# A change to a kernel

A Trainium2 kernel in raw Bass. Each change is traced through the code before it is run; then its result is given, and at the end why.

## The inputs

From the reference program:

~~~python
D_MODEL = 1024
BATCH = 1
SEQ = 1024
DEPTH = 1
D_RNN = 512
N_RNN_BLOCKS = 8
RNN_BLOCK = D_RNN // N_RNN_BLOCKS
CONV_WIDTH = 4
LRU_C = 8.0
N_HEADS = 8
HEAD_DIM = 64
D_ATTN = N_HEADS * HEAD_DIM
N_IDX_HEADS = 8
IDX_DIM = 64
MAX_TOPK = 256
Q_BLOCK = 128
D_MIX = D_RNN + D_ATTN
SPLITS = (D_RNN, D_RNN, D_ATTN, HEAD_DIM, HEAD_DIM, D_ATTN, N_IDX_HEADS * IDX_DIM, IDX_DIM, N_IDX_HEADS)
D_IN = sum(SPLITS)
EPS = 1e-6
kernel_name = "hymba_rglru_dsa_adaln_block"
_drawn_inputs = setup_inputs
def setup_inputs(seed: int = 0) -> dict:
    key = jax.random.key(seed)
    ks = jax.random.split(key, 16)
    f32 = jnp.float32
    x = jax.random.normal(ks[0], (BATCH, SEQ, D_MODEL), f32)
    c = jax.random.normal(ks[1], (BATCH, D_MODEL), f32)
    norm_g = 1.0 + 0.02 * jax.random.normal(ks[2], (DEPTH, D_MODEL), f32)
    ada_w = jax.random.normal(ks[3], (DEPTH, D_MODEL, 3 * D_MODEL), f32) * (0.5 * D_MODEL ** -0.5)
    ada_b = 0.02 * jax.random.normal(ks[4], (DEPTH, 3 * D_MODEL), f32)
    w_in = jax.random.normal(ks[5], (DEPTH, D_MODEL, D_IN), f32) * (D_MODEL ** -0.5)
    conv_w = jax.random.normal(ks[6], (DEPTH, CONV_WIDTH, D_RNN), f32) * (CONV_WIDTH ** -0.5)
    conv_b = 0.02 * jax.random.normal(ks[7], (DEPTH, D_RNN), f32)
    lru_wx = jax.random.normal(ks[8], (DEPTH, N_RNN_BLOCKS, RNN_BLOCK, RNN_BLOCK), f32) * (RNN_BLOCK ** -0.5)
    lru_bx = 0.02 * jax.random.normal(ks[9], (DEPTH, D_RNN), f32)
    lru_wa = jax.random.normal(ks[10], (DEPTH, N_RNN_BLOCKS, RNN_BLOCK, RNN_BLOCK), f32) * (RNN_BLOCK ** -0.5)
    lru_ba = 0.02 * jax.random.normal(ks[11], (DEPTH, D_RNN), f32)
    a_c = jax.random.uniform(ks[12], (DEPTH, D_RNN), f32, 0.9, 0.999)
    a0 = a_c ** (1.0 / LRU_C)
    lru_a = jnp.log(a0) - jnp.log1p(-a0)
    w_out = jax.random.normal(ks[13], (DEPTH, D_MIX, D_MODEL), f32) * (D_MIX ** -0.5)
    final_g = 1.0 + 0.02 * jax.random.normal(ks[14], (D_MODEL,), f32)
    return {"x": x, "c": c, "norm_g": norm_g, "ada_w": ada_w, "ada_b": ada_b, "w_in": w_in,
            "conv_w": conv_w, "conv_b": conv_b, "lru_wx": lru_wx, "lru_bx": lru_bx,
            "lru_wa": lru_wa, "lru_ba": lru_ba, "lru_a": lru_a, "w_out": w_out, "final_g": final_g}
def setup_inputs(seed=0):
    import zlib
    import numpy as np
    out = dict(_drawn_inputs(seed))
    spreads = {}
    factors = {'norm_g': 8.0, 'conv_b': 3.405, 'lru_bx': 39.484, 'lru_ba': 41.867, 'final_g': 8.875}
    for name, (base, spread) in spreads.items():
        noise = np.random.default_rng([zlib.crc32(name.encode()), seed]).standard_normal(out[name].shape)
        drawn = base * np.exp(spread * noise) if base else spread * noise
        out[name] = __import__('jax').numpy.asarray(drawn.astype(out[name].dtype))
    for name, factor in factors.items():
        out[name] = (out[name] * factor).astype(out[name].dtype)
    return out
~~~

## The kernel

This version passes the check below. Parts that the changes do not touch are left out, as marked.

~~~python
from contextlib import ExitStack
import concourse.bass as bass
from concourse import mybir
F32 = mybir.dt.float32
F32R = mybir.dt.float32r
BF16 = mybir.dt.bfloat16
F16 = mybir.dt.float16
I32 = mybir.dt.int32
P = 128
S = 1024
D = 1024
KC = D // P
NT = S // P
HALF = 512
HD = 64
NH = 8
D_RNN = 512
CT = D_RNN // P
CONV = 4
LRU_C = 8.0
TOPK = 256
EPS = 1e-6
BIG = 3.0e38
MOD_GROUPS = [(0, KC // 2), (KC // 2, KC)]
SEARCH_BITS = 31
COL = dict(xr=0, gr=512, q=1024, kv=1536, ga=1664, qi=2176, kiwi=2688)
D_IN = 2760
TILES = [("kiwi", 0, 72)] + [("qi", p, P) for p in range(4)]
# ... lines 29 to 31 left out
NJ = len(TILES)
J = {(kind, n): j for j, (kind, n, _) in enumerate(TILES)}
STEPS = {j: 1 if t[0] == "gate" else KC for j, t in enumerate(TILES)}
SLAB = {}
# ... lines 36 to 38 left out
SLAB_TILE = {w: j for j, w in SLAB.items()}
NW = len(SLAB)
SLAB_BUF = {w: w if w < 4 else (w - 1) % 3 for w in range(NW)}
SLAB_PREV = {w: max([v for v in range(w) if SLAB_BUF[v] == SLAB_BUF[w]], default=None) for w in range(NW)}
FIRST = 3
PROJ_PAIR = {j: j if j < FIRST else (j + 1) % 2 for j in range(NJ)}
PROJ_PREV = {j: max([i for i in range(j) if PROJ_PAIR[i] == PROJ_PAIR[j]], default=None) for j in range(NJ)}
PICK = [7, 6, 5, 4, 3, 2]
ACT_COLS = 3
PAIRS = ((7, 2), (6, 3), (5, 4))
UNITS = [(i, h) for h in range(NH) for a, b in PAIRS for i in (a, b)]
def keys_of(i):
    return (i + 1) * P
SCORE_OFF = {i: sum(keys_of(t) for t in range(2, i)) for i in range(2, NT)}
BIAS_OFF = {i: sum(keys_of(t) for t in range(i)) for i in range(NT)}
RAW_KINDS = ("kiwi", "qi", "kv", "q")
RAW_USE = [j for j, t in enumerate(TILES) if t[0] in RAW_KINDS]
EVAC = {j: n for n, j in enumerate(j for j, t in enumerate(TILES) if t[0] not in ("xr", "gr"))}
QS = [j for j in RAW_USE if TILES[j][0] in ("qi", "q")]
ATT = [1, 0, 4, 7, 6, 5, 3, 2]
LAG_T = 2
LAG_PV = LAG_T + 2
LAG_O = LAG_T + 3
LAG_Y = LAG_T + 10
LAG_OUT = LAG_T + 12
LAST_STEP = 64 + LAG_OUT
MASK_ORDER = (3, 4, 5, 0, 1, 2)
CMP_AT = {0: 4, 1: 5, 2: 0, 3: 1, 4: 2}
TIE_AT = {2: (3, 4), 3: (5,), 4: (0,), 5: (1,), 6: (2,)}
FLIP_AT = {3 + n: c for n, c in enumerate(MASK_ORDER)}
RANK_AT = {4 + n: c for n, c in enumerate(MASK_ORDER)}
BIAS_AT = {5 + n: c for n, c in enumerate(MASK_ORDER)}
WO_START = 10
OUT_START = 20
PIECES = {g: [2 * (g - OUT_START), 2 * (g - OUT_START) + 1] for g in range(OUT_START, 2 * OUT_START - LAG_OUT)}
PIECES.update({g: [g - LAG_OUT] for g in range(2 * OUT_START - LAG_OUT, LAST_STEP)})
PIECES.update({LAST_STEP - 8 + n: [56 + o] for n, o in enumerate((0, 1, 4, 5, 2, 3, 6, 7))})
HEAD_UNITS = 2 * len(PICK)
FIRST_US = dict(PE=32.0, ACT=61.0, DVE=62.0, POOL=44.0, SP=44.0)
FIRST_STEP_US = (3.7, 0.06, 0.7)
EVAC_LAG = 2.5
SPLIT_US = 3.9
COUNT_A_US = (1.38, 1.27, 1.16)
COUNT_US = (0.98, 0.84, 0.71)
OWN_US = 0.45
UPDATE_US = 0.48
UPDATE_LAG = 0.8
TABLE = {"silu": "silu", "sig": "sigmoid", "decay": "sigmoid", "root": "sqrt"}
def stages():
    work = {}
    def add(engine, event, us, rank, *after):
        work[event] = (engine, us, rank, [a if isinstance(a[0], tuple) else (a, 0.1) for a in after])
    raw_use = [j for j, t in enumerate(TILES) if t[0] in RAW_KINDS]
    stacks = [j for j, t in enumerate(TILES) if t[0] in ("qi", "q")]
    for j, (kind, n, _) in enumerate(TILES):
# ... lines 94 to 107 left out
        if kind not in ("xr", "gr"):
            need = [done] + (rnn_free[-1:] if kind in RAW_KINDS else [])
            if kind in RAW_KINDS and raw_use.index(j):
                need.append(("after", raw_use[raw_use.index(j) - 1]))
            if kind == "qi" and stacks.index(j):
                need.append(("stack", stacks[stacks.index(j) - 1]))
            if (kind, n) == ("q", 0):
                need += [("vtr",), ("after", J["gate", 0])]
# ... lines 116 to 120 left out
            need = [("evac", j)]
            if kind in ("qi", "q") and stacks.index(j):
                need.append(("stack", stacks[stacks.index(j) - 1]))
            if kind == "gate":
                need.append(("gateb",))
# ... lines 126 to 199 left out
    add("DVE", ("own_thr",), 0.3, 0, ("own", SEARCH_BITS - 1))
    add("ACT", ("cmp", MASK_ORDER[0]), 1.0, 5, ("own_thr",))
    free = dict(FIRST_US)
    end = {}
# ... lines 204 to 237 left out
ORDER = stages()
SLOT, PAIR, BEFORE = {}, {}, {}
# ... lines 240 to 244 left out
XT_BANK = [u % 4 if u < KC else 2 + u % 4 for u in range(2 * KC)]
IDX_SLOTS = max(SLOT["idx", u] for u in range(len(UNITS))) + 1
def pt_ring():
    uses = {}
    for g in range(LAST_STEP + 1):
        if g >= LAG_Y and (g - LAG_Y) % 8 == 0 and (g - LAG_Y) // 8 < NT:
            uses["Y", (g - LAG_Y) // 8, 0] = len(uses)
        if LAG_T <= g < 64 + LAG_T:
            i = ATT[(g - LAG_T) // 8]
            for b in range((keys_of(i) + HALF - 1) // HALF):
                uses["T", g - LAG_T, b] = len(uses)
    return uses
PT_USE = pt_ring()
def use_t(use):
    return sum(what == "T" and u < use for (what, n, b), u in PT_USE.items())
def last_t(g):
    return max(u for (what, n, b), u in PT_USE.items() if what == "T" and n == g)
PT_BY_USE = {u: key for key, u in PT_USE.items()}
def layer_kernel(nc, x, small, ada_w, ada_b, w_tiles, lru_wx, lru_wa, w_out, final_g, out):
    ALU = mybir.AluOpType
    ACT = mybir.ActivationFunctionType
    X = mybir.AxisListType.X
    with ExitStack() as ctx:
        def sem(name):
            return ctx.enter_context(nc.semaphore(name))
# ... lines 270 to 272 left out
        def region(size):
            at = free[0]
            free[0] += size
            assert free[0] <= end, (free[0], end)
            return at
        def sb(name, at, shape, dt=F32):
            t = nc.alloc_sbuf_tensor_at(name, shape, dt, offset=at)
            return t
        R_H = region(65536)
        ada = [[sb(f"ada{k}_{n}", R_H + 32768 * (k // 4) + 16384 * n + 4096 * (k % 4), [P, 2, D // 2]) for n in range(2)] for k in range(KC)]
        h_hi = sb("h_hi", R_H, [P, KC, S], F32R)
        h_lo = sb("h_lo", R_H + 32768, [P, KC, S], F32R)
        wo_hi = sb("wo_hi", R_H, [P, KC, D], F32R)
        wo_raw = sb("wo_raw", R_H + 32768, [P, KC, D])
        wo_lo = sb("wo_lo", R_H + 32768, [P, KC, D], F32R)
        R_W = region(24576)
        w_raw = [sb(f"w_raw{b}", R_W + 4096 * b, [P, KC, P]) for b in range(3)]
        w_lo = [sb(f"w_lo{b}", R_W + 4096 * b, [P, KC, P], F32R) for b in range(3)]
        w_hi = [sb(f"w_hi{b}", R_W + 12288 + 4096 * b, [P, KC, P], F32R) for b in range(3)]
        prob = [sb(f"prob{b}", R_W + 4096 * b, [P, S]) for b in range(2)]
        prob_early = sb("prob_early", R_W + 2048, [P, keys_of(1)])
        pt_hi = sb("pt_hi", R_W + 8192, [P, NT, 2, P], F32R)
        pt_lo = sb("pt_lo", R_W + 16384, [P, NT, 2, P], F32R)
        R_Q = region(32768)
        x_sb = sb("x_sb", R_Q, [P, NT, D])
        qs = sb("qs", R_Q, [P, NH, S], F32R)
        w_raw.append(sb("w_raw3", R_Q + 6 * 4096, [P, KC, P]))
        w_lo.append(sb("w_lo3", R_Q + 6 * 4096, [P, KC, P], F32R))
        w_hi.append(sb("w_hi3", R_Q + 7 * 4096, [P, KC, P], F32R))
        R_K = region(8192)
        key_hi = sb("key_hi", R_K, [P, S], F32R)
        key_lo = sb("key_lo", R_K + 4096, [P, S], F32R)
        R_V = region(4096)
        lru_w = sb("lru_w", R_V, [P, 2, CT, P])
        v_pair = sb("v_pair", R_V, [P, NT, P], F32R)
        R_S = region(4 * sum(keys_of(i) for i in range(2, NT)))
        score_sb = sb("score_sb", R_S, [P, sum(keys_of(i) for i in range(2, NT))])
        tie = {}
        for i in range(2, NT):
            tie[i] = sb(f"tie{i}", R_S + 4 * SCORE_OFF[i], [P, keys_of(i)], BF16)
        R_B = region(2 * sum(keys_of(i) for i in range(NT)))
        bias_sb = sb("bias_sb", R_B, [P, sum(keys_of(i) for i in range(NT))], BF16)
        acc = sb("acc", R_B, [P, 2 * D])
        relu_sb = [sb(f"relu{b}", R_B + 4096 * b, [P, S]) for b in range(2)]
        junk = {i: bias_sb[:, BIAS_OFF[i]:BIAS_OFF[i] + keys_of(i)] for i in range(NT)}
        R_R = region(12288)
        raw = sb("raw", R_R, [P, S])
        half_hi = sb("half_hi", R_R + 4096, [P, S], F32R)
        half_lo = sb("half_lo", R_R + 8192, [P, S], F32R)
        gate_b = sb("gate_b", R_R + 4096, [P, D])
        v_raw = sb("v_raw", R_R + 8192, [P, NT, HD])
        tri = sb("tri", R_R, [P, S], BF16)
        tie_t = [sb("tie_t0", R_R + 2048, [P, S], BF16), sb("tie_t1", R_W + 5120, [P, S], BF16)]
        x_res = [sb("x_res0", R_R, [P, D]), sb("x_res1", R_S, [P, D])]
        yr_hi = [sb(f"yr_hi{b}", R_S + 4096 + 2048 * b, [P, CT, P], F32R) for b in range(2)]
        pv_sb = [sb(f"pv{b}", R_R + 4096 + 1024 * b, [P, 2, P]) for b in range(2)]
        o_sb = sb("o_sb", R_R + 6144, [P, NH * HD])
        prob_late = sb("prob_late", R_S + 12288, [P, S])
        sq_junk = sb("sq_junk", R_S + 16384, [P, HALF], BF16)[:, :]
        at = (R_R + 8192, R_S + 8192)
        ya_hi = [sb(f"ya_hi{b}", at[b], [P, 4, P], F32R) for b in range(2)]
        ya_raw = [sb(f"ya_raw{b}", at[b] + 2048, [P, 4, P]) for b in range(2)]
        ya_lo = [sb(f"ya_lo{b}", at[b] + 2048, [P, 4, P], F32R) for b in range(2)]
        R_YR = region(16384)
        R_GA = region(16384)
        xt = sb("xt", R_YR, [P, KC, S])
        ada_g = sb("ada_g", R_YR, [P, KC, D])
        yr = sb("yr", R_YR, [P, CT, S])
        yr_lo = sb("yr_lo", R_YR, [P, CT, S], F32R)
        ga = sb("ga", R_GA, [P, 4, S])
        R_G = region(4096)
        rnn = {}
        for n, name in enumerate(("gr0", "xc", "th", "gr1")):
            rnn[name] = sb("rnn_" + name, R_GA + 4096 * n, [P, S])
        for n, name in enumerate(("gx", "a", "s")):
            rnn[name] = sb("rnn_" + name, R_R + 4096 * n, [P, S])
        gate_bc = sb("gate_bc", R_G, [P, D])
        gate_acc = sb("gate_acc", R_G, [P, D])
        q_free = sb("q_free", R_Q, [P, NH, S])
        fg_bc = q_free[:, :, 0:P]
        yg = [q_free[:, 4 * n:4 * n + 4, P:2 * P] for n in range(2)]
        ident = sb("ident", region(512), [P, P])
        fold = sb("fold", region(256), [P, HD])
        ident_b = sb("ident_b", region(256), [P, P], BF16)
        sm = sb("sm", region(256), [P, 64])
        tinies = sb("tinies", region(896), [P, 224])
        used = [0]
        def tiny(n, dt=F32):
            used[0] += n
            assert used[0] <= 224
            t = tinies[:, used[0] - n:used[0]]
            return t if dt == F32 else t.bitcast(dt)
        c_act = tiny(KC)
# ... lines 366 to 388 left out
        pairs = [ctx.enter_context(nc.psum_tensor(f"pair{b}", [P, 2 * HALF], F32)) for b in range(4)]
# ... lines 390 to 392 left out
        rank_banks = (psum[5], psum[7])
        own_miss = psum[7][:, 0:len(PICK) - ACT_COLS].bitcast(I32)
        low, carry = (psum[7][:, ACT_COLS * n:ACT_COLS * (n + 1)].bitcast(I32) for n in (2, 3))
        small_in = sem("small_in")
# ... lines 397 to 465 left out
        bias_ok = sem("bias_ok")
# ... lines 467 to 476 left out
        t_ps = sem("t_ps")
# ... lines 478 to 489 left out
        x1_ok = sem("x1_ok")
        x1_last = sem("x1_last")
        xres_in = [sem(f"xres_in{b}") for b in range(2)]
        sq1_ok = sem("sq1_ok")
# ... lines 494 to 498 left out
        def bank(b, w=HALF):
            return psum[b][:, 0:w]
        def prob_of(g):
            return (prob[0], prob[1], prob_late if g >= 16 else prob_early)[g % 3]
        def out_bank(ti, half):
            return bank(3) if ti < NT - 1 else bank(4 + half)
        def f32(ap):
            return ap.bitcast(F32)
        def slab_use(w):
            return sum(SLAB_BUF[v] == SLAB_BUF[w] for v in range(w + 1))
        block = ctx.enter_context(nc.Block())
        @block.sync
        def _(sp):
            def load_slab(w):
                kind, n, width = TILES[SLAB_TILE[w]]
                c0 = COL[kind] + n * P
                if w == FIRST:
                    sp.wait_ge(xt_ps, 2 * KC)
                if SLAB_PREV[w] is not None:
                    sp.wait_ge(proj_done, SLAB_TILE[SLAB_PREV[w]] + 1)
                src = w_tiles[:, KC * c0:KC * (c0 + width)].rearrange("p (k c) -> p k c", k=KC)
                sp.dma_start(w_raw[SLAB_BUF[w]][:, :, 0:width], src).then_inc(w_in_s[SLAB_BUF[w]], 16)
            sp.dma_start(sm[:, :], small).then_inc(small_in, 16)
            def load_x(t):
                sp.dma_start(x_sb[:, t, :], x[t * P:(t + 1) * P, :]).then_inc(x_in[t], 16)
            def load_ada(k, n):
                src = ada_w[k * P:(k + 1) * P, 0:2 * D].rearrange("p (b m) -> p b m", b=2)
                sp.dma_start(ada[k][n][:, :, :], src[:, :, n * (D // 2):(n + 1) * (D // 2)]).then_inc(ada_in[k][n], 16)
# ... lines 527 to 545 left out
            for o in ORDER["SP"]:
                if o[0] == "load":
                    load_slab(o[1])
                if o[0] == "stack":
# ... lines 550 to 552 left out
                    else:
                        sp.wait_ge(halves_ok, RAW_USE.index(o[1]) + 1)
                    if kind in ("kiwi", "kv"):
                        s = keyi_dup if kind == "kiwi" else key_dup
                        sp.dma_start(f32(key_hi[64:128, :]), f32(key_hi[0:64, :])).then_inc(s, 16)
                        sp.dma_start(f32(key_lo[64:128, :]), f32(key_lo[0:64, :])).then_inc(s, 16)
                    else:
# ... lines 560 to 562 left out
                        if kind == "qi":
                            sp.wait_ge(halves_ok, RAW_USE.index(o[1]) + 1)
                        for dst, src in ((qs[64:128, even, :], half_lo[0:64, :]), (qs[0:64, odd, :], half_lo[64:128, :])):
                            sp.dma_start(f32(dst), f32(src)).then_inc(stacked, 16)
# ... lines 567 to 575 left out
            for m in range(KC):
                sp.dma_start(wo_raw[:, m, :], w_out[m * P:(m + 1) * P, :]).then_inc(wo_in[m], 16)
            sp.wait_ge(bias_ok, len(PICK))
            sp.wait_ge(halves_ok, len(RAW_USE))
            sp.wait_ge(evac_done, len(EVAC))
            for ti in range(2):
                sp.dma_start(x_res[ti][:, :], x[ATT[ti] * P:(ATT[ti] + 1) * P, :]).then_inc(xres_in[ti], 16)
            sp.wait_ge(att_ps, 16)
            sp.dma_start(fg_bc, final_g.rearrange("(a c q) -> a c q", a=1, q=P).partition_broadcast(P)).then_inc(fg_in, 16)
            for ti, i in enumerate(ATT):
                if ti == NT - 1:
                    for half in range(2):
                        t = slice(half * HALF, (half + 1) * HALF)
                        sp.wait_ge(last_ok, half + 1)
                        sp.dma_start(out[i * P:(i + 1) * P, t], x_res[ti % 2][:, t]).then_inc(out_dma, 16)
                    break
                sp.wait_ge(fin_ok, ti + 1)
                sp.dma_start(out[i * P:(i + 1) * P, :], x_res[ti % 2][:, :]).then_inc(out_dma, 16)
                if ti + 2 < NT:
                    nxt = ATT[ti + 2]
                    sp.wait_ge(out_dma, 16 * (ti + 1))
                    sp.dma_start(x_res[ti % 2][:, :], x[nxt * P:(nxt + 1) * P, :]).then_inc(xres_in[ti % 2], 16)
            sp.wait_ge(out_dma, 16 * (NT + 1))
        @block.gpsimd
        def _(pool):
            chained = [0]
            def link(ins):
                chained[0] += 1
                ins.then_inc(pool_c, 1)
                pool.wait_ge(pool_c, chained[0])
# ... lines 606 to 612 left out
            def root(t):
                pool.wait_ge(sq_ok, t + 1)
                link(nc.gpsimd.tensor_scalar(ss[:, t:t + 1], ss[:, t:t + 1], 1.0 / D, EPS, ALU.mult, ALU.add))
                nc.gpsimd.tensor_tensor(rstd[:, t:t + 1], ss[:, t:t + 1], n_half[:, :], ALU.pow).then_inc(rstd_ok, 1)
            def split_slab(w):
                pool.wait_ge(w_in_s[SLAB_BUF[w]], 16 * slab_use(w))
                width = TILES[SLAB_TILE[w]][2]
                if SLAB_PREV[w] is not None:
                    pool.wait_ge(proj_done, SLAB_TILE[SLAB_PREV[w]] + 1)
                src, hi, lo = (t[SLAB_BUF[w]][:, :, 0:width] for t in (w_raw, w_hi, w_lo))
                link(nc.gpsimd.tensor_scalar(hi, src, 1.0, 0.0, ALU.mult, ALU.add))
                nc.gpsimd.tensor_tensor(lo[:, 0:4, :], src[:, 0:4, :], f32(hi)[:, 0:4, :], ALU.subtract)
                nc.gpsimd.tensor_tensor(lo[:, 4:8, :], src[:, 4:8, :], f32(hi)[:, 4:8, :], ALU.subtract).then_inc(w_split, 1)
            def causal(i):
                d = score_sb[:, SCORE_OFF[i] + i * P:SCORE_OFF[i] + keys_of(i)]
                nc.gpsimd.affine_select(out=d, in_=d, compare_op=ALU.is_ge, fill=-BIG, base=0,
                                        pattern=[[-1, P]], channel_multiplier=1).then_inc(masked, 1)
# ... lines 630 to 694 left out
            def split_yr(ti):
                i = ATT[ti]
                pool.wait_ge(yr_hi_ok, ti + 1)
                t = slice(i * P, (i + 1) * P)
                nc.gpsimd.tensor_tensor(yr_lo[:, :, t], yr[:, :, t], f32(yr_hi[ti % 2][:, :, :]), ALU.subtract).then_inc(yr_ok, 1)
# ... lines 700 to 702 left out
            for ti in range(NT):
                if ti < NT - 1:
                    pool.wait_ge(xres_in[ti % 2], 16 * (ti // 2 + 1))
                    for half in range(2):
                        pool.wait_ge(y_ok, 2 * ti + half + 1)
                        xs = x_res[ti % 2][:, half * HALF:(half + 1) * HALF].rearrange("p (c q) -> p c q", q=P)
                        nc.gpsimd.tensor_tensor(xs, yg[half], xs, ALU.add).then_inc(x1_ok, 1)
                if ti + 2 < NT:
                    split_yr(ti + 2)
                pool.wait_ge(sq1_ok, 2 * (ti + 1))
                link(nc.gpsimd.tensor_tensor(ssq[:, 2:3], ssq[:, 0:1], ssq[:, 1:2], ALU.add))
                link(nc.gpsimd.tensor_scalar(ssq[:, 2:3], ssq[:, 2:3], 1.0 / D, EPS, ALU.mult, ALU.add))
                nc.gpsimd.tensor_tensor(ssq[:, 3:4], ssq[:, 2:3], n_half[:, :], ALU.pow).then_inc(rstd1_ok, 1)
                if ti < NT - 1:
                    pool.wait_ge(scaled, ti + 1)
                    xs = x_res[ti % 2][:, :].rearrange("p (c q) -> p c q", q=P)
                    nc.gpsimd.tensor_tensor(xs, xs, fg_bc, ALU.mult).then_inc(fin_ok, 1)
        @block.scalar
        def _(act):
# ... lines 722 to 725 left out
            def square(t):
                act.wait_ge(x_in[t], 16)
                if t >= 2:
                    act.wait_ge(sq_ok, t - 1)
                nc.scalar.activation((raw, gate_b)[t % 2][:, :], x_sb[:, t, :], ACT.Square, accum_out=ss[:, t:t + 1]).then_inc(sq_ok, 1)
            def copy_xt(u):
                half, k = divmod(u, KC)
                act.wait_ge(xt_ps, u + 1)
                nc.scalar.activation(xt[:, k, half * HALF:(half + 1) * HALF], bank(XT_BANK[u]), ACT.Copy).then_inc(xt_act, 1)
            def modulate(k):
                act.wait_ge(mod_ok, k // (KC // 2) + 1)
                act.wait_ge(xt_act, KC + k + 1)
                shift, scale = mod[:, k:k + 1], mod[:, 8 + k:9 + k]
                nc.scalar.activation(h_hi[:, k, :], xt[:, k, :], ACT.Identity, bias=shift, scale=scale).then_inc(h_hi_ok, 1)
                act.wait_ge(h_hi_ok, k + 1)
                nc.scalar.activation(xt[:, k, :], xt[:, k, :], ACT.Identity, bias=shift, scale=scale).then_inc(h_full, 1)
# ... lines 742 to 753 left out
            def evacuate(j):
# ... lines 755 to 771 left out
                if kind == "qi" and n:
                    act.wait_ge(stacked, 64 * QS.index(j))
                dst = gate_bc if kind == "gate" else raw
                if kind == "kv":
# ... lines 776 to 789 left out
            def search(it, c):
                if it:
                    act.wait_ge(cand_a, ACT_COLS * (it - 1) + c + 1)
                elif c == 0:
                    act.wait_ge(prep_ok, 1)
                    act.wait_ge(signed, ACT_COLS)
                i = PICK[c]
                nc.scalar.activation(junk[i], score_sb[:, SCORE_OFF[i]:SCORE_OFF[i] + keys_of(i)], ACT.Sign,
                                     bias=cand[:, c:c + 1], scale=-1.0, accum_out=cnt[:, c:c + 1]).then_inc(count_a, 1)
            def compare(c):
                i = PICK[c]
                n = keys_of(i)
                t = bias_sb[:, BIAS_OFF[i]:BIAS_OFF[i] + n]
                nc.scalar.activation(t, score_sb[:, SCORE_OFF[i]:SCORE_OFF[i] + n], ACT.Sign, bias=neg_thr[:, c:c + 1],
                                     scale=sign[:, c:c + 1], accum_out=cnt[:, c:c + 1]).then_inc(compared, 1)
            relus = 0
            for o in ORDER["ACT"]:
# ... lines 807 to 846 left out
                if o[0] == "sign":
                    act.wait_ge(sign_ok, 1)
                    for c in range(ACT_COLS):
                        i = PICK[c]
                        sc = score_sb[:, SCORE_OFF[i]:SCORE_OFF[i] + keys_of(i)]
                        nc.scalar.activation(sc, sc, ACT.Copy, scale=sign[:, c:c + 1]).then_inc(signed, 1)
# ... lines 853 to 862 left out
            def yr_half(ti):
                i = ATT[ti]
                if ti >= 2:
                    act.wait_ge(out_ps, 2 * (ti - 1))
                nc.scalar.activation(yr_hi[ti % 2][:, :, :], yr[:, :, i * P:(i + 1) * P], ACT.Copy).then_inc(yr_hi_ok, 1)
            act.wait_ge(rnn_done, CT)
            for g in range(LAST_STEP + 1):
                if g == OUT_START - 4:
                    act.wait_ge(bias_ok, len(PICK))
                    yr_half(0)
                    yr_half(1)
# ... lines 874 to 883 left out
                if LAG_T <= g < 64 + LAG_T:
                    i = ATT[(g - LAG_T) // 8]
                    pair, hh = divmod(g - LAG_T, 2)
                    if hh == 0 and pair:
# ... lines 888 to 894 left out
                if g < 64:
                    i = ATT[g // 8]
                    n = keys_of(i)
                    act.wait_ge(att_min, g + 1)
# ... lines 899 to 906 left out
                if g in FLIP_AT:
                    k = MASK_ORDER.index(FLIP_AT[g])
                    n = keys_of(PICK[FLIP_AT[g]])
                    act.wait_ge(flip_ps, k + 1)
                    if k >= 2:
                        act.wait_ge(rank_ps, k - 1)
                    nc.scalar.activation(tie_t[k % 2][:, 0:n], flipped[:, 0:n], ACT.Copy).then_inc(flip_ok, 1)
                for o in PIECES.get(g - 1, ()):
                    if o % 8 == 7 and o // 8 < NT - 1:
                        ti = o // 8
                        act.wait_ge(rstd1_ok, ti + 1)
                        nc.scalar.activation(x_res[ti % 2][:, :], x_res[ti % 2][:, :], ACT.Copy, scale=ssq[:, 3:4]).then_inc(scaled, 1)
                for o in PIECES.get(g, ()):
                    if o % 4 != 3:
                        continue
                    ti, half = divmod(o // 4, 2)
                    if ti < NT - 1:
                        act.wait_ge(x1_ok, 2 * ti + half + 1)
                    else:
                        act.wait_ge(x1_last, half + 1)
                    if ti and not half:
                        act.wait_ge(rstd1_ok, ti)
                    if ti + half:
                        act.wait_ge(sq1_ok, 2 * ti + half)
                    nc.scalar.activation(sq_junk, x_res[ti % 2][:, half * HALF:(half + 1) * HALF], ACT.Square,
                                         accum_out=ssq[:, half:half + 1]).then_inc(sq1_ok, 1)
                    if half:
                        if ti + 2 < NT:
                            yr_half(ti + 2)
                if WO_START <= g < WO_START + KC:
                    m = g - WO_START
                    act.wait_ge(wo_in[m], 16)
                    nc.scalar.activation(wo_hi[:, m, :], wo_raw[:, m, :], ACT.Copy).then_inc(wo_hi_ok, 1)
        @block.vector
        def _(dve):
            chained = [0]
            def link(ins):
                chained[0] += 1
                ins.then_inc(dve_c, 1)
                dve.wait_ge(dve_c, chained[0])
# ... lines 947 to 968 left out
            def normalize(t):
                dve.wait_ge(rstd_ok, t + 1)
                nc.vector.tensor_scalar(x_sb[:, t, :], x_sb[:, t, :], rstd[:, t:t + 1], None, ALU.mult).then_inc(xn_ok, 1)
            def accumulate(k, n):
                g0, g1 = MOD_GROUPS[n]
                v_acc = acc[:, :].rearrange("p (b m) -> p b m", b=2)[:, :, g0 * P:g1 * P]
                dve.wait_ge(ada_in[k][n], 16)
                if k == 0:
                    dve.wait_ge(c_ok, 1)
                    nc.vector.tensor_scalar(v_acc, ada[k][n][:, :, :], c_act[:, k:k + 1], None, ALU.mult).then_inc(acc_ok[n], 1)
                else:
                    dve.wait_ge(acc_ok[n], k)
                    nc.vector.scalar_tensor_tensor(v_acc, ada[k][n][:, :, :], c_act[:, k:k + 1], v_acc, ALU.mult, ALU.add).then_inc(acc_ok[n], 1)
            def modulation(n):
                g0, g1 = MOD_GROUPS[n]
                dve.wait_ge(mod_ps, n + 1)
                v_mod, v_ps, v_b = (t.rearrange("p (b k) -> p b k", b=2)[:, :, g0:g1] for t in (mod[:, :], psum[7 - n][:, 0:16], sm[:, 16:32]))
                link(nc.vector.tensor_tensor(v_mod, v_ps, v_b, ALU.add))
                nc.vector.scalar_tensor_tensor(mod[:, 8 + g0:8 + g1], mod[:, 8 + g0:8 + g1], 1.0, sm[:, 8 + g0:8 + g1], ALU.add, ALU.mult).then_inc(mod_ok, 1)
            def low_half(k):
                dve.wait_ge(h_full, k + 1)
                nc.vector.tensor_tensor(h_lo[:, k, :], xt[:, k, :], f32(h_hi[:, k, :]), ALU.subtract).then_inc(h_lo_ok, 1)
# ... lines 991 to 1007 left out
            def cols(c, t):
                return t[:, c:c + 1]
            def scores(c):
                return score_sb[:, SCORE_OFF[PICK[c]]:SCORE_OFF[PICK[c]] + keys_of(PICK[c])]
            def prepare():
                dve.wait_ge(dve_c, chained[0])
                link(nc.vector.tensor_scalar(pick[:, :], cnt[:, :], 0.0, None, ALU.is_ge))
                nc.vector.tensor_scalar(sign[:, :], pick[:, :], 2.0, -1.0, ALU.mult, ALU.add).then_inc(sign_ok, 1)
                for c in range(len(PICK)):
                    n = keys_of(PICK[c])
                    ins = nc.vector.tensor_scalar(cols(c, nK), cols(c, pick), float(n - 2 * TOPK + 1), -float(n - TOPK + 1), ALU.mult, ALU.add)
                link(ins)
                for c in range(ACT_COLS):
                    nc.vector.tensor_scalar(cols(c, lim), cols(c, nK), 2.0, float(keys_of(PICK[c])), ALU.mult, ALU.add)
                nc.vector.memset(cand[:, :].bitcast(I32), 1 << 30).then_inc(prep_ok, 1)
                dve.wait_ge(sign_ok, 1)
# ... lines 1024 to 1026 left out
            def count(c):
                nc.vector.tensor_scalar(junk[PICK[c]], scores(c), cols(c, cand), cols(c, nK), ALU.is_ge, ALU.add,
                                        accum_out=cols(c, cnt)).then_inc(counted, 1)
            own = slice(ACT_COLS, len(PICK))
            icand = cand[:, :].bitcast(I32)
            def bit(it):
                return 1 << (SEARCH_BITS - 1 - it)
            def update(it, c):
                dve.wait_ge(count_a, ACT_COLS * it + c + 1)
                nc.vector.tensor_scalar(cols(c, miss), cols(c, cnt), cols(c, lim), float(bit(it)), ALU.is_gt, ALU.mult).then_inc(miss_a, 1)
                dve.wait_ge(miss_a, ACT_COLS * it + c + 1)
                nc.vector.tensor_scalar(icand[:, c:c + 1], cols(c, miss), bit(it) >> 1, icand[:, c:c + 1],
                                        ALU.bitwise_xor, ALU.bitwise_xor).then_inc(cand_a, 1)
            def narrow_own(it):
                dve.wait_ge(counted, 3 * it + 3)
                nc.vector.tensor_scalar(own_miss, cnt[:, own], 0.0, float(bit(it)), ALU.is_lt, ALU.mult).then_inc(miss_d, 1)
                dve.wait_ge(miss_d, it + 1)
                nc.vector.scalar_tensor_tensor(icand[:, own], own_miss, bit(it) >> 1, icand[:, own],
                                               ALU.bitwise_xor, ALU.bitwise_xor).then_inc(cand_d, 1)
            def own_threshold():
                dve.wait_ge(cand_d, SEARCH_BITS)
                nc.vector.scalar_tensor_tensor(neg_thr[:, own], cand[:, own], -1.0, sign[:, own], ALU.mult, ALU.mult).then_inc(own_thr_ok, 1)
            act_cols = slice(0, ACT_COLS)
            def settle():
                high = poly[:, 0:3].bitcast(I32)
                found = cand[:, act_cols].bitcast(I32)
                dve.wait_ge(cand_a, ACT_COLS * SEARCH_BITS)
                nc.vector.tensor_scalar(low, found, 0xFFFF, None, ALU.bitwise_and)
                link(nc.vector.tensor_scalar(high, found, 16, None, ALU.logical_shift_right))
                link(nc.vector.tensor_scalar(low, low, 1, None, ALU.add))
                link(nc.vector.tensor_scalar(carry, low, 16, None, ALU.logical_shift_right))
                nc.vector.tensor_scalar(low, low, 0xFFFF, None, ALU.bitwise_and)
                link(nc.vector.tensor_tensor(high, high, carry, ALU.add))
                link(nc.vector.tensor_scalar(high, high, 16, None, ALU.logical_shift_left))
                link(nc.vector.tensor_tensor(thr[:, act_cols].bitcast(I32), high, low, ALU.bitwise_or))
            def settle_counts():
                for c in range(ACT_COLS):
                    ins = nc.vector.tensor_scalar(junk[PICK[c]], scores(c), cols(c, thr), cols(c, nK),
                                                  ALU.is_ge, ALU.add, accum_out=cols(c, cnt))
                link(ins)
                link(nc.vector.scalar_tensor_tensor(thr[:, act_cols], cnt[:, act_cols], 0.0, thr[:, act_cols], ALU.is_ge, ALU.mult))
                nc.vector.tensor_tensor(cand[:, act_cols], thr[:, act_cols], cand[:, act_cols], ALU.max).then_inc(thr_ok, 1)
                dve.wait_ge(thr_ok, 1)
                nc.vector.scalar_tensor_tensor(neg_thr[:, act_cols], cand[:, act_cols], -1.0, sign[:, act_cols], ALU.mult, ALU.mult).then_inc(thr_ok, 1)
            def ties(c):
                i = PICK[c]
                n = keys_of(i)
                dve.wait_ge(compared, MASK_ORDER.index(c) + 1)
                nc.vector.tensor_scalar(cols(c, nK), cols(c, cnt), -0.5, -0.5 * (n - 2 * TOPK), ALU.mult, ALU.add).then_inc(dve_c, 1)
                chained[0] += 1
                nc.vector.tensor_scalar(tie[i][:, :], bias_sb[:, BIAS_OFF[i]:BIAS_OFF[i] + n], 0.0, None, ALU.is_equal).then_inc(tie_ok, 1)
            def biases(c):
# ... lines 1079 to 1089 left out
                link(ins)
                nc.vector.tensor_scalar(bias_sb[:, BIAS_OFF[i]:BIAS_OFF[i] + n], tie[i][:, :], BIG, None, ALU.mult).then_inc(bias_ok, 1)
            sums = 0
            for o in ORDER["DVE"]:
# ... lines 1094 to 1121 left out
                if o[0] == "nonneg":
                    c = o[1]
                    dve.wait_ge(masked, c + 1)
                    dve.wait_ge(dve_c, chained[0])
                    nc.vector.tensor_scalar(junk[PICK[c]], scores(c), 0.0, -float(TOPK), ALU.is_ge, ALU.add,
                                            accum_out=cols(c, cnt)).then_inc(dve_c, 1)
                    chained[0] += 1
# ... lines 1129 to 1140 left out
                if o[0] == "sum":
# ... lines 1142 to 1151 left out
                    else:
                        dve.wait_ge(summed, sums - len(PICK) + 1)
                        nc.vector.scalar_tensor_tensor(dst, src, w, dst, ALU.mult, ALU.add).then_inc(summed, 1)
                    sums += 1
# ... lines 1156 to 1166 left out
                    if step == 3:
                        dve.wait_ge(gx_ok, ct + 1)
                        dve.wait_ge(rnn_dve, 5 * ct + 2)
                        nc.vector.tensor_tensor(sq, sq, rnn["gx"][:, :], ALU.mult).then_inc(rnn_dve, 1)
                    if step == 4:
                        dve.wait_ge(rnn_dve, 5 * ct + 4)
                        nc.vector.tensor_tensor_scan(yr[:, ct, :], th, sq, 0.0, ALU.mult, ALU.add).then_inc(rnn_dve, 1)
            dve.wait_ge(bias01_ok, 2)
            for g in range(LAST_STEP + 1):
                if g < 64:
                    i = ATT[g // 8]
                    n = keys_of(i)
                    if g == 16:
                        dve.wait_ge(bias_ok, len(PICK))
                    dve.wait_ge(att_ps, g + 1)
                    if g >= 3:
                        dve.wait_ge(t_ps, last_t(g - 3) + 1)
                    nc.vector.tensor_tensor_reduce(out=prob_of(g)[:, 0:n], in0=pairs[2 + g % 2][:, 0:n], in1=bias_sb[:, BIAS_OFF[i]:BIAS_OFF[i] + n],
                                                   scale=HD ** -0.5, scalar=BIG, op0=ALU.add, op1=ALU.min,
                                                   accum_out=negmax[:, g % 3:g % 3 + 1]).then_inc(att_min, 1)
                if g == 0:
                    settle()
                if g == 1:
                    settle_counts()
                if g in BIAS_AT:
                    biases(BIAS_AT[g])
                for c in TIE_AT.get(g, ()):
                    ties(c)
                for o in PIECES.get(g, ()):
                    if o % 4 != 3:
                        continue
                    ti, half = divmod(o // 4, 2)
                    dve.wait_ge(out_ps, 2 * ti + half + 1)
                    if ti + half == 0:
                        dve.wait_ge(gate_ok, 1)
                    if ti:
                        dve.wait_ge(x1_ok, 2 * (ti - 1) + half + 1)
                    nc.vector.tensor_tensor(yg[half], out_bank(ti, half).rearrange("p (c q) -> p c q", q=P),
                                            gate_bc[:, half * HALF:(half + 1) * HALF].rearrange("p (c q) -> p c q", q=P), ALU.mult).then_inc(y_ok, 1)
                    if ti == NT - 1:
                        if half == 0:
                            dve.wait_ge(xres_in[ti % 2], 16 * (ti // 2 + 1))
                        dve.wait_ge(y_ok, 2 * ti + half + 1)
                        xs = x_res[ti % 2][:, half * HALF:(half + 1) * HALF].rearrange("p (c q) -> p c q", q=P)
                        nc.vector.tensor_tensor(xs, yg[half], xs, ALU.add).then_inc(x1_last, 1)
                if g >= LAG_Y and (g - LAG_Y) % 8 == 0 and (g - LAG_Y) // 8 < NT:
                    ti = (g - LAG_Y) // 8
                    i = ATT[ti]
                    use = PT_USE["Y", ti, 0]
                    dve.wait_ge(t_ps, use + 1)
# ... lines 1217 to 1219 left out
                    if ti == 1:
                        dve.wait_ge(bias_ok, len(PICK))
                    nc.vector.tensor_tensor(ya_raw[ti % 2][:, :, :], psum[use % 2][:, :].rearrange("p (c q) -> p c q", q=P),
                                            ga[:, :, i * P:(i + 1) * P], ALU.mult).then_inc(ya_mul, 1)
                    dve.wait_ge(ya_hi_ok, ti + 1)
                    nc.vector.tensor_tensor(ya_lo[ti % 2][:, :, :], ya_raw[ti % 2][:, :, :], f32(ya_hi[ti % 2][:, :, :]), ALU.subtract).then_inc(ya_ok, 1)
                if LAG_T <= g < 64 + LAG_T:
                    i = ATT[(g - LAG_T) // 8]
                    hh = (g - LAG_T) % 2
                    for b in range((keys_of(i) + HALF - 1) // HALF):
# ... lines 1230 to 1251 left out
            for half in range(2):
                t = slice(half * HALF, (half + 1) * HALF)
                xs = x_res[(NT - 1) % 2][:, t].rearrange("p (c q) -> p c q", q=P)
                nc.vector.scalar_tensor_tensor(xs, xs, ssq[:, 3:4], fg_bc[:, 4 * half:4 * half + 4, :], ALU.mult, ALU.mult).then_inc(last_ok, 1)
        @block.tensor
        def _(pe):
            pe.wait_ge(ident_ok, 1)
            def transpose_x(u):
                half, k = divmod(u, KC)
                pe.wait_ge(xn_ok, 4 * (half + 1))
                if half:
                    pe.wait_ge(xt_act, max(KC, u - 3))
                elif u >= 4:
                    pe.wait_ge(xt_act, u - 3)
                for t in range(4):
                    ins = nc.tensor.transpose(psum[XT_BANK[u]][:, t * P:(t + 1) * P], x_sb[:, 4 * half + t, k * P:(k + 1) * P], ident[:, :])
                ins.then_inc(xt_ps, 1)
            def mod_sums(g):
                g0, g1 = MOD_GROUPS[g]
                pe.wait_ge(acc_ok[g], KC)
                for n in [*range(g0, g1), *range(KC + g0, KC + g1)]:
                    ins = nc.tensor.matmul(psum[7 - g][:, n:n + 1], acc[:, n * P:(n + 1) * P], ones[:, :], start=True, stop=True)
                ins.then_inc(mod_ps, 1)
# ... lines 1275 to 1289 left out
            def kstep(j, k):
                kind, n, width = TILES[j]
                banks = proj_ps[PROJ_PAIR[j]]
                if k == 0:
# ... lines 1294 to 1302 left out
                    else:
                        pe.wait_ge(evac_done, EVAC[PROJ_PREV[j]] + 1)
                        if before in ("kiwi", "qi"):
                            pe.wait_ge(halves_ok, RAW_USE.index(PROJ_PREV[j]) + 1)
                if kind == "gate":
                    for half in range(2):
# ... lines 1309 to 1318 left out
            def first_two(k):
                for low in range(2):
                    for j in range(2):
                        first_part(j, k, low)
            def third(k):
                for low in range(2):
                    first_part(2, k, low)
# ... lines 1326 to 1387 left out
            def wait_pt_free(use):
                what, n, _ = PT_BY_USE[use - 2]
                if what == "T":
                    pe.wait_ge(t_lo, use_t(use - 2) + 1)
                else:
                    pe.wait_ge(ya_mul, n + 1)
            pe.wait_ge(key_dup, 32)
            pe.wait_ge(stacked, 16 * 32)
            pe.wait_ge(v_ok, 1)
            for g in range(LAST_STEP + 1):
                if g < 64:
                    i, h = ATT[g // 8], g % 8
                    n = keys_of(i)
                    if g >= 2:
                        pe.wait_ge(att_min, g - 1)
                    else:
                        pe.wait_ge(v_evac, 1)
                    if g == 16:
                        pe.wait_ge(bias_ok, len(PICK))
                    for c in range(0, n, HALF):
                        w = min(HALF, n - c)
                        dst = psum[4 + 2 * (g % 2) + c // HALF][:, 0:w]
                        nc.tensor.matmul(dst, qs[:, h, i * P:(i + 1) * P], key_hi[:, c:c + w], start=True, stop=False)
                        ins = nc.tensor.matmul(dst, qs[:, h, i * P:(i + 1) * P], key_lo[:, c:c + w], start=False, stop=True)
                    ins.then_inc(att_ps, 1)
                if g in FLIP_AT:
                    k = MASK_ORDER.index(FLIP_AT[g])
                    i = PICK[FLIP_AT[g]]
                    if k == 0:
                        pe.wait_ge(tri_ok, 1)
# ... lines 1418 to 1424 left out
                for o in PIECES.get(g, ()):
                    ti, piece = divmod(o, 8)
                    i = ATT[ti]
                    half = piece // 4
                    if piece % 4 == 0:
# ... lines 1430 to 1457 left out
                if g >= LAG_PV and (g - LAG_PV) % 2 == 0 and (g - LAG_PV) // 2 < 32:
                    q = (g - LAG_PV) // 2
                    i = ATT[q // 4]
                    last_use = last_t(2 * q + 1)
                    pe.wait_ge(t_lo, use_t(last_use) + 1)
# ... lines 1463 to 1470 left out
                if LAG_T <= g < 64 + LAG_T:
                    i = ATT[(g - LAG_T) // 8]
                    if g == LAG_T:
                        pe.wait_ge(evac_done, len(EVAC))
# ... lines 1475 to 1491 left out
                if g in RANK_AT:
                    k = MASK_ORDER.index(RANK_AT[g])
                    i = PICK[RANK_AT[g]]
                    n = keys_of(i)
                    pe.wait_ge(flip_ok, k + 1)
                    if k == 0:
                        pe.wait_ge(thr_ok, 2)
                    else:
                        pe.wait_ge(bias_ok, k)
                    for b in range(0, n, HALF):
                        w = min(HALF, n - b)
# ... lines 1503 to 1508 left out
def kernel(**inputs):
# ... lines 1510 to 1513 left out
    def cols(v):
        return v.reshape(-1, P).T
# ... lines 1516 to 1528 left out
    args = [nc.dram_tensor(f"in_{k}", v.shape, mybir.dt.from_np(v.dtype), kind="ExternalInput").ap() for k, v in arrays.items()]
    out = nc.dram_tensor("out", (S, D), F32, kind="ExternalOutput").ap()
# ... lines 1531 to 1534 left out
~~~

## The check

Each version is built for the chip and then run in the instruction-level simulator with its race detector on. The run must end, and the outputs must be finite and agree with the reference within bounds. A version can fail by a data race, a semaphore race, a deadlock, NaN or inf, wrong values, a read of memory that it has not written, or a refusal by the build. The simulator fills memory that was never written with NaN and refuses most reads of bytes that still belong to an earlier tile. The race detector takes semaphore waits and drains, with what follows from them, as order. Queue order serves between TensorE's matmuls and transposes, except in the row-tile case below; on another engine it does not order a compute instruction's write after an earlier compute instruction's read, whatever the distance. It also counts as data races, when nothing orders them, two engines on one PSUM bank and 32-partition quadrant, reads included; two matmuls from different row tiles of one tiling mode into one bank and quadrant; and two Pool instructions in which different Q7 cores both read or both write the same 16 partitions, the cores being counted from each operand's start partition. A wait on an engine's compute instruction covers its earlier compute instructions. Most reads of SBUF or PSUM bytes last written under another tensor's name are refused, padding included.

## Change 1, to the kernel above

~~~diff
--- before.py
+++ after.py
@@ -55,7 +55,7 @@
 RAW_USE = [j for j, t in enumerate(TILES) if t[0] in RAW_KINDS]
 EVAC = {j: n for n, j in enumerate(j for j, t in enumerate(TILES) if t[0] not in ("xr", "gr"))}
 QS = [j for j in RAW_USE if TILES[j][0] in ("qi", "q")]
-ATT = [1, 0, 4, 7, 6, 5, 3, 2]
+ATT = [1, 3, 0, 4, 7, 6, 5, 2]
 LAG_T = 2
 LAG_PV = LAG_T + 2
 LAG_O = LAG_T + 3
@@ -68,8 +68,8 @@
 FLIP_AT = {3 + n: c for n, c in enumerate(MASK_ORDER)}
 RANK_AT = {4 + n: c for n, c in enumerate(MASK_ORDER)}
 BIAS_AT = {5 + n: c for n, c in enumerate(MASK_ORDER)}
-WO_START = 10
-OUT_START = 20
+WO_START = 6
+OUT_START = 15
 PIECES = {g: [2 * (g - OUT_START), 2 * (g - OUT_START) + 1] for g in range(OUT_START, 2 * OUT_START - LAG_OUT)}
 PIECES.update({g: [g - LAG_OUT] for g in range(2 * OUT_START - LAG_OUT, LAST_STEP)})
 PIECES.update({LAST_STEP - 8 + n: [56 + o] for n, o in enumerate((0, 1, 4, 5, 2, 3, 6, 7))})
@@ -290,7 +290,7 @@
         w_lo = [sb(f"w_lo{b}", R_W + 4096 * b, [P, KC, P], F32R) for b in range(3)]
         w_hi = [sb(f"w_hi{b}", R_W + 12288 + 4096 * b, [P, KC, P], F32R) for b in range(3)]
         prob = [sb(f"prob{b}", R_W + 4096 * b, [P, S]) for b in range(2)]
-        prob_early = sb("prob_early", R_W + 2048, [P, keys_of(1)])
+        prob_early = sb("prob_early", R_W + 2048, [P, keys_of(3)])
         pt_hi = sb("pt_hi", R_W + 8192, [P, NT, 2, P], F32R)
         pt_lo = sb("pt_lo", R_W + 16384, [P, NT, 2, P], F32R)
         R_Q = region(32768)
@@ -322,7 +322,7 @@
         gate_b = sb("gate_b", R_R + 4096, [P, D])
         v_raw = sb("v_raw", R_R + 8192, [P, NT, HD])
         tri = sb("tri", R_R, [P, S], BF16)
-        tie_t = [sb("tie_t0", R_R + 2048, [P, S], BF16), sb("tie_t1", R_W + 5120, [P, S], BF16)]
+        tie_t = [sb("tie_t0", R_R + 2048, [P, S], BF16), sb("tie_t1", R_W + 6144, [P, S], BF16)]
         x_res = [sb("x_res0", R_R, [P, D]), sb("x_res1", R_S, [P, D])]
         yr_hi = [sb(f"yr_hi{b}", R_S + 4096 + 2048 * b, [P, CT, P], F32R) for b in range(2)]
         pv_sb = [sb(f"pv{b}", R_R + 4096 + 1024 * b, [P, 2, P]) for b in range(2)]
@@ -349,8 +349,8 @@
         gate_bc = sb("gate_bc", R_G, [P, D])
         gate_acc = sb("gate_acc", R_G, [P, D])
         q_free = sb("q_free", R_Q, [P, NH, S])
-        fg_bc = q_free[:, :, 0:P]
-        yg = [q_free[:, 4 * n:4 * n + 4, P:2 * P] for n in range(2)]
+        fg_bc = q_free[:, :, ATT[0] * P:ATT[0] * P + P]
+        yg = [q_free[:, 4 * n:4 * n + 4, ATT[1] * P:ATT[1] * P + P] for n in range(2)]
         ident = sb("ident", region(512), [P, P])
         fold = sb("fold", region(256), [P, HD])
         ident_b = sb("ident_b", region(256), [P, P], BF16)
@@ -1176,8 +1176,8 @@
                 if g < 64:
                     i = ATT[g // 8]
                     n = keys_of(i)
-                    if g == 16:
-                        dve.wait_ge(bias_ok, len(PICK))
+                    if g % 8 == 0 and i in PICK:
+                        dve.wait_ge(bias_ok, MASK_ORDER.index(PICK.index(i)) + 1)
                     dve.wait_ge(att_ps, g + 1)
                     if g >= 3:
                         dve.wait_ge(t_ps, last_t(g - 3) + 1)
@@ -1402,7 +1402,7 @@
                         pe.wait_ge(att_min, g - 1)
                     else:
                         pe.wait_ge(v_evac, 1)
-                    if g == 16:
+                    if g % 8 == 0 and i == 4:
                         pe.wait_ge(bias_ok, len(PICK))
                     for c in range(0, n, HALF):
                         w = min(HALF, n - c)
~~~

### Trace

1. Diff hunks in order.
- `ATT` becomes `[1, 3, 0, 4, 7, 6, 5, 2]`: tile 3 holds g=8..15, tile 0 g=16..23, tile 4 g=24..31.
- `WO_START` 10→6, `OUT_START` 20→15: timing of `wo_hi`, `yr_half` and `PIECES`.
- `prob_early` grows to 512 floats (2048 B).
- `tie_t1` moves from R_W+5120 to R_W+6144.
- `fg_bc` takes the q columns of `ATT[0]`, `yg` those of `ATT[1]`.
- DVE: `bias_ok` wait at the start of each picked tile, with a per-tile count.
- PE: `bias_ok` wait moves to the start of tile 4.

2. Bias wait for tile 3. PICK.index(3)=4 and MASK_ORDER.index(4)=1, so DVE waits `bias_ok` ≥ 2 at g=8. `BIAS_AT` = {5:3, 6:4, 7:5, 8:0, 9:1, 10:2}; the second increment is issued by DVE at g=6, before g=8. Its rank comes from PE at g=5 (`RANK_AT`), which needs the flip from ACT at g=4. Nothing there needs g=8, so no cycle. Tile 4: index 0, count 1; tile 7: 4; tile 6: 5; tile 5: 6; tile 2: 3. Each count matches its own bias.

3. PE scores of tile 3 at g=8..15 alongside ranks at g=4..9. Scores use `psum[4 + 2 * (g % 2) + c // HALF]`; with n=512 only c=0 exists, so banks 4 and 6. `rank_banks` are banks 5 and 7. Disjoint. Tile 0 at g=16 also needs only banks 4 and 6. Tile 4, the first with two banks, waits `bias_ok` ≥ 6 at g=24 through `i == 4`. That closes the PSUM question.

4. Probability buffers. For g<16, `prob[0]` with 512 keys spans R_W+0..2048, `prob_early` 2048..4096, `prob[1]` 4096..6144, and `tie_t1` 6144..8192, where `pt_hi` begins. All adjacent, none overlapping. At g=17 `prob_late` starts, R_S+12288. Tile 0 writes 512 B there, inside old scores of tile 6 (9728..12800); `tie[6]` ends at 11264. Tile 4 at g=26 writes up to 14848, touching `tie[7]` at 12800, but DVE waits `bias_ok` ≥ 6 at g=20 through `if ti == 1`. The larger write is covered.

5. Are the q columns free for `fg_bc` and `yg`? `fg_bc` is columns 128..255 (tile 1); SP loads it after `att_ps` ≥ 16, past both tile 1 and tile 3. `yg` is columns 384..511 (tile 3), last read by PE at g=15. The first `yg` write follows `out_ps` ≥ 1 from pieces 0..3, which PE issues up to g=17, after the g=15 scores. Closed by `dve.wait_ge(out_ps, 2 * ti + half + 1)`.

6. PIECES by hand. LAG_OUT = 14, LAST_STEP = 78. First range is `range(15, 16)`: g=15 → [0, 1]. Then from 16: g=16 → [2], g=17 → [3], g=18 → [4], g=21 → [7]. So the first piece with o % 4 == 3 is at g=17, and the next at g=21. `yr_half(0)` and `yr_half(1)` fall at g=11, after the DVE biases of g=10; the ACT wait `bias_ok` ≥ 6 resolves. `yr_hi` occupies R_S+4096..8192, outside live data by then.

7. What does ACT write at g=17? `nc.scalar.activation(sq_junk, x_res[...], ACT.Square, ...)`, 512 BF16 values. `sq_junk = sb("sq_junk", R_S + 16384, [P, HALF], BF16)` spans R_S+16384..17408. R_S is `4 * sum(keys_of(i) for i in range(2, NT))` = 4·(384+512+640+768+896+1024) = 4·4224 = 16896 B. The next region is R_B, so R_B = R_S+16896. `sq_junk` therefore covers R_B+0..512.

8. Who owns R_B+0..512? `bias_sb` is at R_B with `BIAS_OFF[0]` = 0: tile 0 takes 128 BF16 = 256 B, R_B+0..256. Tile 1 starts at 256 and takes 512 B, half inside the junk. Under the old order, tiles 1 and 0 finished by g=15 and the first square came at g=21 (pieces [2, 3]), so both biases were dead. Now tile 0 is attended at g=16..23, and DVE reads `bias_sb[:, 0:128]` as `in1` at each of those eight steps.

9. Is the ACT write ordered against those reads? Before the square ACT has passed `act.wait_ge(att_min, g + 1)` = 18, covering reads up to g=17, and `x1_ok` ≥ 1, which follows the `yg` multiply of DVE at g=17. Nothing makes ACT wait for `att_min` 19..24. On the DVE side, the g=18 read waits `att_ps` ≥ 19 and `t_ps` for step 15. PE at g=18 waits `att_min` ≥ 17. None of these follows the square. The t_ps waits at g=19 and g=20 concern steps 16 and 17, whose ACT work precedes the square.

10. Consequence. The read at g=18 and the ACT write at g=17 are unordered: a data race on R_B+0..256. From g=21, the wait on step 18's transposes follows ACT work issued after the square, so those reads come after the overwrite and meet bytes last written as `sq_junk`. That read would be refused too, under another tensor's name. In time, the square starts only after a DVE multiply, two semaphore hops and a Pool add, whereas the DVE read of g=18 needs scores already allowed to run ahead and the transposes of step 15. The read at g=18 probably comes first, and the later ACT write then closes the race. If the write comes first, the read is both racy and refused.

11. Remaining places. `wo_hi` at g=6..13 still waits `wo_in[m]`, a DMA issued before the attention loads. `x_res` loads still wait `bias_ok` ≥ 6 on SP. The bodies of `biases` and `evacuate` are partly left out and change nothing above, since region sizes and the read slice are printed.

12. Forecast. The certain fault is the overlap of `sq_junk` with tile 0's bias while tile 0 is still being attended. It exists on every schedule, because no wait links the g=17 square with the g=18 read. The refused read of foreign bytes at g=21..23 comes behind it. A data race is the likeliest first report, with the foreign-name read as the alternative.

Verdict before the run: it fails with a data race (chance of passing: 4 in 100).

### Result

The version failed with a data race.

~~~text
RaceCondition: Single-core race (core 0)
WRITE(sq_junk_120) without proper synchronization with prior op READ(bias_sb_100) which is DVE instruction #637, but this WRITE is only synchronized with DVE instructions through #633.
Prior Instruction I-3187 : DVE TENSOR_TENSOR_REDUCE_ADD_MIN wait:S[t_ps]>=17 out=[dt.float32@prob0_79_set:[[1024, 128], [1, 128]], dt.float32@tinies_146_set+185:[[224, 128], [1, 1]]] in=[dt.float32@pair2_set:[[1024, 128], [1, 128]], dt.bfloat16@bias_sb_100_set:[[4608, 128], [1, 128]], 300000000000000000000000000000000000000, 0.125] isa_opcode=174 verify=True op_name=TENSOR_TENSOR_REDUCE_ADD_MIN rd1_en=True subdim=0 shape=CustomDveShape.TTSS imm2=0.0 row=1 perf_max=0 stateful=False 
Current Instruction I-1428 : ACT Activation wait:S[x1_ok]>=1 out=[dt.bfloat16@sq_junk_120_set:[[512, 128], [1, 512]], dt.float32@tinies_146_set+206:[[224, 128], [1, 1]]] in=[dt.float32@x_res0_112_set:[[1024, 128], [1, 512]], 0, 1, 0] func=ActivationFunctionType.Square  update:S[sq1_ok]++1
~~~

## Trying a fix

Step 10 found it. The prior read, I-3187 with `t_ps` >= 17, `prob0` and `pair2`, is DVE's g=18 read of tile 0's bias; the current write, I-1428 with `x1_ok` >= 1, is ACT's g=17 square into `sq_junk`.

~~~diff
--- before.py
+++ after.py
@@ -329,5 +329,5 @@
         o_sb = sb("o_sb", R_R + 6144, [P, NH * HD])
         prob_late = sb("prob_late", R_S + 12288, [P, S])
-        sq_junk = sb("sq_junk", R_S + 16384, [P, HALF], BF16)[:, :]
+        sq_junk = sb("sq_junk", R_B + 2 * BIAS_OFF[ATT[1]], [P, HALF], BF16)[:, :]
         at = (R_R + 8192, R_S + 8192)
         ya_hi = [sb(f"ya_hi{b}", at[b], [P, 4, P], F32R) for b in range(2)]
~~~

The scratch now covers R_B+1536..2560, exactly the 1024 bytes of tile 3's bias. Its last attention read is at g=15, and before the first square ACT has waited `att_min` >= 18. Tile 0 keeps its bias through g=23, and tile 2's ends at 1536. The remaining risk is a hidden fault of the earlier output pieces or the reordered tiles in left-out lines; the printed counts and spaces fit. Chance of passing: 83 in 100.

The patched version passed the check.

The pass confirms that the scratch now lies over bytes with no read left to come; the patched version was not run on a chip. The patch cures the fault: it adds no wait and keeps every part of the change. The new place depends on `ATT[1]` being a tile with at least 512 keys whose attention ends before the first square, so another order of tiles would need this line checked again.

## Why change 1 failed

The deciding rule comes from the check and the message: the write must be ordered after the earlier read on the other engine.

Before the change tile 0 ended at g=15 and the first square came at g=21, behind the `att_min` waits that covered those reads.

A chip would be harmed (not run). The g=21..23 reads follow ACT's g=18 work through `t_ps`, hence come after the overwrite, so they take squares as the mask bias. This is inferred: the ACT work on the probabilities and the PE transposes that carry this order are in left-out lines.

The trace in hindsight. Steps 7 to 9 decided it. Step 4 has false numbers: "old scores of tile 6 (9728..12800)" should be 9216..12800, since `SCORE_OFF[6]` is 2304; "`tie[6]` ends at 11264" should be 11008. Its conclusion stands, as 11008 is below 12288. The result settles step 10's doubt: the g=18 read came first and the later write was reported. The message bears out the g=18 read of steps 10 and 12; whether the reads at g=19 and g=20 are also unordered depends on left-out lines of the ACT and DVE loops. The foreign-name read at g=21..23 was not reached; the patched version squares into tile 3's bias instead, which has no read left, so it lacks that fault. Step 11's left-out bodies bore no weight.

To carry over. When a change reorders tiles or starts a later phase sooner, add up in bytes every scratch tensor that shares memory with other data, also past the end of its region, and check that each read of the data under it is ordered before the scratch write.
